# A change to a kernel

A Trainium2 kernel in Tile. Each change is traced through the code before it is run; then its result is given, and at the end why.

## The inputs

From the reference program:

~~~python
D_MODEL = 1024
BATCH = 1
SEQ = 1024
DEPTH = 1
D_MIX = D_MODEL
ATTN_HEADS = 8
ATTN_KV_HEADS = 2
ATTN_HEAD_DIM = 64
ATTN_GROUP = ATTN_HEADS // ATTN_KV_HEADS
WINDOW = 128
BLOCK = 128
N_BUCKETS = 32
MAX_DISTANCE = 128
GDN_HEADS = 4
GDN_HEAD_DIM = 128
CONV_K = 5
CHUNK = 64
N_DIR = 2
D_FF = 4 * D_MODEL
EPS = 1e-6
ATTN_Q = ATTN_HEADS * ATTN_HEAD_DIM
ATTN_KV = ATTN_KV_HEADS * ATTN_HEAD_DIM
GDN_W = GDN_HEADS * GDN_HEAD_DIM
D_IN = ATTN_Q + 2 * ATTN_KV + 4 * GDN_W + 2 * N_DIR * GDN_HEADS
SPLIT_POINTS = (ATTN_Q,
                ATTN_Q + ATTN_KV,
                ATTN_Q + 2 * ATTN_KV,
                ATTN_Q + 2 * ATTN_KV + 3 * GDN_W,
                ATTN_Q + 2 * ATTN_KV + 4 * GDN_W,
                ATTN_Q + 2 * ATTN_KV + 4 * GDN_W + N_DIR * GDN_HEADS)
N_BRANCH = 3
BRANCH_WIDTH = D_MODEL // 2
POOL_WINDOWS = (2, 4, 8, 16)
N_POOL_GROUPS = len(POOL_WINDOWS)
POOL_GROUP = BRANCH_WIDTH // N_POOL_GROUPS
CONV_K_2 = 3
SB_HEAD_DIM = 64
def setup_inputs(seed=0):
    out = dict(first_inputs(seed))
    for name, value in second_inputs(seed + 1).items():
        if name != "x":
            out[name + "_2"] = value
    return out
def setup_inputs(seed=0):
    import zlib
    import numpy as np
    out = dict(_drawn_inputs(seed))
    spreads = {}
    factors = {'norm_mix_w': 2.724,
     'attn_sink': 64.0,
     'gdn_norm_w': 4.465,
     'conv_b_2': 8.0,
     'norm_ffn_w': 8.0}
    for name, (base, spread) in spreads.items():
        noise = np.random.default_rng([zlib.crc32(name.encode()), seed]).standard_normal(out[name].shape)
        drawn = base * np.exp(spread * noise) if base else spread * noise
        out[name] = __import__('jax').numpy.asarray(drawn.astype(out[name].dtype))
    for name, factor in factors.items():
        out[name] = (out[name] * factor).astype(out[name].dtype)
    return out
~~~

## The kernel

This version passes the check below. Parts that the changes do not touch are left out, as marked.

~~~python
from contextlib import ExitStack
import numpy as np
import concourse.bass as bass
import concourse.tile as tile
from concourse import mybir
from concourse._compat import with_exitstack
F32 = mybir.dt.float32
F32R = mybir.dt.float32r
AF = mybir.ActivationFunctionType
ALU = mybir.AluOpType
AX = mybir.AxisListType
PSUM = bass.MemoryType.PSUM
DRAM = bass.MemoryType.DRAM
P = 128
T = 1024
NEG = -1e30
EPS = 1e-6
_BACK = [0, 1, 2, 3, 4, 5, 6, 7, 8, 8, 8, 8] + [9] * 4 + [10] * 7 + [11] * 9 + [12] * 14 + [13] * 18 + [14] * 27 + [15] * 38
def _bucket(rel):
    return _BACK[abs(rel)] + (16 if rel > 0 else 0)
def _constants():
    i = np.arange(P)
# ... lines 23 to 35 left out
    for u in range(512):
        r = u - 255
        if abs(r) <= 128:
            rel[_bucket(r), u] = 1.0
        else:
            rel[32:, u] = NEG
    return {"cst": np.ascontiguousarray(cst), "rel": rel}
@with_exitstack
def tile_hybrid_layers(ctx, tc, a, out):
    nc = tc.nc
    act, dve, gp, pe, sp = nc.scalar, nc.vector, nc.gpsimd, nc.tensor, nc.sync
    dma = sp.dma_start
    put = act.dma_start
    def pool(c, name, bufs=1, **k):
        k.setdefault("reuse_waits", "tile")
        return c.enter_context(tc.tile_pool(name=name, bufs=bufs, **k))
    act.preload_act_table_set("natural_log_exp_and_others")
    cp = pool(ctx, "const")
    sm = pool(ctx, "small", 4)
    wp = pool(ctx, "weights")
    tp = pool(ctx, "tmp", 4)
    pmc = ctx.enter_context(ExitStack())
    pm = [pool(pmc, "pmm", 2, space=PSUM)]
    dr = pool(ctx, "dram", 1, space=DRAM)
    def scratch(name, shape):
        return dr.tile(shape, F32, name=name, tag=name)
    def tmp(tag="t", bufs=3):
        return tp.tile([P, 512], F32, name=tag, tag=tag, bufs=bufs)
    def f32(x):
        return x.bitcast(F32)
    ident = cp.tile([P, P], F32, name="ident")
    dma(ident, a["cst"][:, 0:P])
    cc = cp.tile([P, 4], F32, name="cc")
    dve.memset(cc[:, 0:1], 1.0)
    dve.memset(cc[:, 1:2], 1.28e-10)
    dve.memset(cc[:, 2:3], -0.5)
    dve.memset(cc[:, 3:4], 0.5)
    one, c_gdn, mhalf, phalf = (cc[:, j : j + 1] for j in range(4))
    junk = cp.tile([P, 512], F32, name="junk")
    def split(H, L, src, eng=None):
        act.copy(H, src)
        (eng or dve).tensor_sub(L, src, f32(H))
    busy = [False]
    def weight(src, n=1):
        raw = wp.tile([P, 512], F32, name="raw", tag="raw", bufs=3)
        dma(raw.rearrange("p (k m) -> p k m", k=n), src.rearrange("(k p) m -> p k m", p=P))
        H, L = (wp.tile([P, 512], F32R, name=f"w{q}", tag=f"w{q}", bufs=8) for q in "hl")
        if busy[0]:
            dve.tensor_copy(H, raw)
            gp.tensor_sub(L, raw, f32(H))
        else:
            split(H, L, raw, gp)
        return H, L
    def rows(W, k, c0):
        return weight(W[k * P : (k + 1) * P, c0 : c0 + 512])
    def cols(W, c0, n, K=8):
        g = [weight(W[k * P : (k + n) * P, c0 : c0 + 512 // n], n) for k in range(0, K, n)]
        def tile_of(k, m):
            c = (k % n) * (512 // n) + m * P
            return tuple(x[:, c : c + P] for x in g[k // n])
        return tile_of
    def dense(*args, **kw):
        for _ in dense_parts(*args, **kw):
            pass
    def dense_parts(W, c0, n, acts, epi, K=8, by_half=False):
        g = cols(W, c0, n, K)
        M = 4 // n
        for m, h in [(m, h) for h in range(2) for m in range(M)] if by_half else [(m, h) for m in range(M) for h in range(2)]:
            ps = acc512()
            for k in range(K):
                mm3(ps, g(k, m), acts[k][h], k == 0, k == K - 1)
                if k < K - 1:
                    yield
            epi(m, h, ps)
            yield
    def mm3(ps, A, B, first, last, asl=slice(None), bsl=slice(None)):
        pe.matmul(ps, A[0][:, asl], B[0][:, bsl], start=first, stop=False)
        pe.matmul(ps, A[0][:, asl], B[1][:, bsl], start=False, stop=False)
        pe.matmul(ps, A[1][:, asl], B[0][:, bsl], start=False, stop=last)
    def acc512():
        return pm[0].tile([P, 512], F32, name="mm", tag="mm")
    def sigmoid(s, x):
        act.activation(s, x, AF.Exp, scale=-1.0)
        dve.tensor_scalar(s, s, 1e18, 1.0, op0=ALU.min, op1=ALU.add)
        act.activation(s, s, AF.Ln)
        act.activation(s, s, AF.Exp, scale=-1.0)
    def rstd_of(halves):
        st = sm.tile([P, 8], F32, name="st", tag="st")
        for j in range(2):
            act.activation(junk, halves[j], AF.Square, accum_out=st[:, j : j + 1])
        return rstd_from(st)
    def rstd_from(sums):
        st = sm.tile([P, 8], F32, name="st2", tag="st2")
        dve.tensor_add(st[:, 2:3], sums[:, 0:1], sums[:, 1:2])
        dve.tensor_scalar(st[:, 3:4], st[:, 2:3], 1.0 / T, EPS, op0=ALU.mult, op1=ALU.add)
        gp.tensor_tensor(st[:, 4:5], st[:, 3:4], mhalf, op=ALU.pow)
        return st[:, 4:5]
    def to_units(halves, rs, i, wb, U, banks):
        cs = slice((i % 4) * P, (i % 4) * P + P)
        for j in range(2):
            xs = tmp()
            dve.scalar_tensor_tensor(xs, halves[j], rs, wb[:, 512 * j : 512 * j + 512], op0=ALU.mult, op1=ALU.mult)
            ps = banks[j]
            for q in range(4):
                pe.transpose(ps[:, q * P : q * P + P], xs[:, q * P : q * P + P], ident)
            H, L = (u[:, :, cs] for u in U[i // 4][j])
            pq = ps.rearrange("p (k t) -> p k t", k=4)
            act.copy(H, pq)
            dve.tensor_sub(L, pq, f32(H))
    def units(pl, name):
        return [[(pl.tile([P, 4, 512], F32R, name=f"{name}h", tag=name), pl.tile([P, 4, 512], F32R, name=f"{name}l", tag=name))
                 for _ in range(2)] for _ in range(2)]
    def kts(U, n=8):
        return [[tuple(u[:, k % 4, :] for u in U[h][k // 4]) for h in range(2)] for k in range(n)]
    W1 = a["w_in"][0]
    qa_d, ka_d = scratch("qa_d", [512, T]), scratch("ka_d", [P, T])
    gk_d, gq_d, gv_d = (scratch(f"g{n}_d", [4, P, T]) for n in "kqv")
    zs_d = scratch("zs_d", [512, T])
    at_d = scratch("at_d", [8, P, 4, P])
    line_d, wide_d = scratch("line_d", [8, 512]), scratch("wide_d", [8, P, 512])
    gc_d, eg_d = scratch("gc_d", [64, P]), scratch("eg_d", [64, P])
    kv_d = scratch("kv_d", [8, 2, P, 512])
    e_d = scratch("e_d", [8, 2, P, 512])
    xbq_d = [[scratch(f"{n}{d}_d", [8, 4, P, P]) for d in range(2)] for n in ("inv", "key", "qry")]
    rb = ctx.enter_context(ExitStack())
    mk = pool(rb, "masks")
    gates = pool(rb, "gates")
    masks = mk.tile([P, 5, P], F32, name="masks")
    tri = (masks[:, 0, :], masks[:, 1, :])
    ones = masks[:, 2, :]
    neg = (masks[:, 3, :], masks[:, 4, :])
    G = {n: gates.tile([P, 2, 8, 4], F32, name=f"G{n}", tag=f"G{n}") for n in
         ("gc", "gl", "beta", "eg", "ed", "el", "br")}
    NR = gates.tile([P, 8, 4], F32, name="NR")
    R2 = gates.tile([P, 8, 4], F32, name="R2")
    SS = gates.tile([P, 8, 4], F32, name="SS")
    bc = gates.tile([P, 24], F32, name="bc")
    cw = gates.tile([P, 5, 12], F32, name="cw")
    gnw = gates.tile([P, 1], F32, name="gnw")
    pb = ctx.enter_context(ExitStack())
    pg = pool(pb, "pg", 2, space=PSUM)
    def bank():
        return pg.tile([P, 512], F32, name="g", tag="g")
    def bank2():
        return pg.tile([P, 512], F32, name="g2", tag="g2", bufs=2)
    halves = pg.tile([P, 2, 4, 64], F32, name="gi", tag="gi", bufs=1)
    by_tap = halves.rearrange("p d h c -> p (d h c)")
    def bank3():
        return pg.tile([P, 512], F32, name="g3", tag="g3", bufs=1)
    vap = pool(rb, "va")
    VA = vap.tile([P, 8, 2, 2, 64], F32R, name="VA")
    AB = vap.tile([P, 8, 16], F32, name="AB")
    sx = ctx.enter_context(ExitStack())
    xp = pool(sx, "xn", 8, side="right")
    s1 = ctx.enter_context(ExitStack())
    cvp = pool(s1, "cv", 4)
    ip = pool(s1, "inv", 1)
    up = pool(s1, "up", 2)
    def up_tile(tag, n=1, bufs=None):
        bufs = bufs or 2
        t = up.tile([P, n, 512], F32, name=tag, tag=tag, bufs=bufs)
        return t[:, 0, :] if n == 1 else t
    XU = units(xp, "xn")
    XN = kts(XU)
    wb = ip.tile([P, T], F32, name="wb", tag="U", bufs=2)
    for i in range(8):
        hx = cvp.tile([P, T + 4], F32, name="cv", tag="cv")[:, :T].rearrange("p (j c) -> p j c", j=2) if 0 < i < 5 else up_tile("e", 2)
        hv = [hx[:, j, :] for j in range(2)]
        dma(hx, a["x"][0][i * P : (i + 1) * P, :].rearrange("p (j c) -> p j c", j=2))
        if i == 0:
            dma(wb, a["norm_mix_w"][0].partition_broadcast(P))
        to_units(hv, rstd_of(hv), i, wb, XU, [bank(), bank2()])
    cur = {}
    def conv_epi(seg, dst):
        def epi(m, h, ps):
            if h == 0:
                cv = cvp.tile([P, T + 4], F32, name="cv", tag="cv")
                cur[seg, m] = cv
                gp.memset(cv[:, 0:2], 0.0)
                gp.memset(cv[:, T + 2 : T + 4], 0.0)
            cv = cur[seg, m]
            act.copy(cv[:, 2 + 512 * h : 514 + 512 * h], ps)
            if h == 0:
                return
            for hh in range(2):
                acc, s = (up_tile("tc", bufs=4) for _ in range(2))
                o = 512 * hh
                c = 4 * seg + m
                part = by_tap if seg != 1 or hh else bank3()
                if seg == 1:
                    act.activation(part, cv[:, o : o + 512], AF.Copy, scale=cw[:, 0, c : c + 1])
                else:
                    dve.tensor_scalar(part, cv[:, o : o + 512], cw[:, 0, c : c + 1], None, op0=ALU.mult)
                for t in range(1, 5):
                    dve.scalar_tensor_tensor(acc if t == 4 else part, cv[:, o + t : o + t + 512], cw[:, t, c : c + 1], part,
                                             op0=ALU.mult, op1=ALU.add)
                sigmoid(s, acc)
                gp.tensor_mul(acc, acc, s)
                put(dst[m, :, o : o + 512], acc)
        return epi
    def q_epi(m, h, ps):
        t = tmp()
        act.activation(t, ps, AF.Copy, scale=0.125)
        put(qa_d[m * P : (m + 1) * P, h * 512 : (h + 1) * 512], t)
    def k_epi(m, h, ps):
        t = up_tile("tq")
        act.copy(t, ps)
        put(ka_d[:, h * 512 : (h + 1) * 512], t)
    def kv_epi(m, h, ps):
        if m == 0:
            return k_epi(m, h, ps)
        t = up_tile("tq")
        act.copy(t, ps)
        pt = bank()
        for q in range(4):
            pe.transpose(pt[:, q * P : q * P + P], t[:, q * P : q * P + P], ident)
        v = pt.rearrange("p (i k d) -> p i k d", i=4, k=2)
        H, L = (VA[:, 4 * h : 4 * h + 4, :, s, :] for s in range(2))
        for i in range(4):
            act.copy(H[:, i], v[:, i])
            dve.tensor_sub(L[:, i], v[:, i], f32(H[:, i]))
    def ab_epi(m, h, ps):
        t = up_tile("tq")
        act.copy(t[:32], ps[:32])
        pt = bank()
        for q in range(4):
            pe.transpose(pt[:, q * 32 : q * 32 + 32], t[:32, q * P : q * P + P], ident[:32, :32])
        ab = pt[:, :P].rearrange("p (i s c) -> p i s c", i=4, s=2)
        act.copy(AB[:, 4 * h : 4 * h + 4, :], ab[:, :, 0])
        dve.tensor_add(AB[:, 4 * h : 4 * h + 4, :], AB[:, 4 * h : 4 * h + 4, :], ab[:, :, 1])
    raw = wp.tile([P, 512], F32, name="raw", tag="raw", bufs=3)
    dma(raw[:, 0:P].rearrange("p (k m) -> p k m", k=8), W1[:, 2816:2832].rearrange("(k p) m -> p k m", p=P))
    WAB = wp.tile([P, 512], F32R, name="wh", tag="wh", bufs=8)[:, 0 : 2 * P].rearrange("p (k s m) -> p k s m", k=8, s=2)
    split(WAB[:, :, 0], WAB[:, :, 1], raw[:, 0:P].rearrange("p (k m) -> p k m", k=8), gp)
    cr = tmp()
    dma(cr[:60, 0:P], a["conv_w"][0].rearrange("t (j p) -> (t j) p", p=P))
    ps = bank()
    pe.transpose(ps[:, 0:60], cr[:60, 0:P], ident[:60, :60])
    dve.tensor_copy(cw, ps[:, 0:60].rearrange("p (t j) -> p t j", t=5))
    dma(masks, a["cst"][:, P : 6 * P].rearrange("p (m c) -> p m c", c=P))
    dma(bc[:, 0:8], a["gdn_dt_bias"][0].rearrange("d h -> (d h)").partition_broadcast(P))
    dma(bc[:, 8:16], a["gdn_a_log"][0].rearrange("d h -> (d h)").partition_broadcast(P))
    dma(bc[:, 16:24], a["attn_sink"][0].partition_broadcast(P))
    dma(gnw, a["gdn_norm_w"].rearrange("o p -> p o"))
    for h in range(2):
        ps = acc512()
        for k in range(8):
            for n in range(2):
                pe.matmul(ps[:32], WAB[:, k].rearrange("p s m -> p (s m)"), XN[k][h][n], start=k + n == 0, stop=k + n == 8)
        ab_epi(0, h, ps)
    def project(c0, epi):
        for j in range(2):
            dense(W1, c0 + 256 * j, 2, XN, lambda m, h, ps, j=j: epi(2 * j + m, h, ps))
    A8 = AB[:, :, 0:8].rearrange("p c (d h) -> p d c h", d=2)
    B8 = AB[:, :, 8:16].rearrange("p c (d h) -> p d c h", d=2)
    def b24(c):
        return bc[:, c : c + 8].rearrange("p (d o h) -> p d o h", d=2, o=1).to_broadcast([P, 2, 8, 4])
    w1, w2 = G["ed"], G["el"]
    for d in range(2):
        dve.tensor_tensor(w1[:, d], A8[:, d], b24(0)[:, d], op=ALU.add)
    act.activation(w2, w1, AF.Abs)
    act.activation(w2, w2, AF.Exp, scale=-1.0)
    act.activation(w2, w2, AF.Ln, bias=one)
    dve.scalar_tensor_tensor(w1, w1, 0.0, w2, op0=ALU.max, op1=ALU.add)
    act.activation(bc[:, 8:16], bc[:, 8:16], AF.Exp)
    for d in range(2):
        dve.scalar_tensor_tensor(w1[:, d], w1[:, d], -1.0, b24(8)[:, d], op0=ALU.mult, op1=ALU.mult)
        dve.tensor_copy(w2[:, d], B8[:, d])
    sigmoid(G["beta"], w2)
    ps = bank()
    for d in range(2):
        pe.matmul(ps[:, 32 * d : 32 * d + 32], tri[d], w1[:, d].rearrange("p c h -> p (c h)"), start=True, stop=True)
    pe.matmul(ps[:, 64:128], ones, w1.rearrange("p d c h -> p (d c h)"), start=True, stop=True)
    flat = {n: G[n].rearrange("p d c h -> p (d c h)") for n in G}
    dve.tensor_copy(flat["gc"], ps[:, 0:64])
    dve.tensor_copy(flat["gl"], ps[:, 64:128])
    act.activation(flat["eg"], flat["gc"], AF.Exp)
    dve.tensor_sub(flat["ed"], flat["gl"], flat["gc"])
    act.activation(flat["ed"], flat["ed"], AF.Exp)
    act.activation(flat["el"], flat["gl"], AF.Exp)
    ps = bank()
    pe.transpose(ps[:64, :P], flat["gc"], ident)
    t = up_tile("kt")
    dve.tensor_copy(t[:64, :P], ps[:64, :P])
    put(gc_d, t[:64, :P])
    act.activation(t[:64, P : 2 * P], t[:64, :P], AF.Exp)
    put(eg_d, t[:64, P : 2 * P])
    dve.tensor_scalar(flat["eg"], flat["eg"], -1.0, None, op0=ALU.mult)
    def chunk_of(src, c, tag):
        t = up_tile(tag)
        dma(t.rearrange("p (h c) -> p h c", h=4), src[:, :, c * P : (c + 1) * P].rearrange("h p c -> p h c"))
        return t
    def hs(h):
        return slice(h * P, (h + 1) * P)
    def by_head(x):
        return x.rearrange("p (h c) -> p h c", h=4)
    project(1280, conv_epi(1, gk_d))
    for c in range(8):
        e = up_tile("e", 2)
        g4 = gc_d.rearrange("(d c h) t -> c d (h t)", d=2, c=8)[c]
        dma(e, g4.partition_broadcast(P))
        for d in range(2):
            for h in range(4):
                dve.scalar_tensor_tensor(e[:, d, hs(h)], e[:, d, hs(h)], G["gc"][:, d, c, h : h + 1], neg[d],
                                         op0=ALU.subtract, op1=ALU.min)
            act.activation(e[:, d], e[:, d], AF.Exp)
        put(e_d[c].rearrange("d i j -> i d j"), e)
    z4 = ip.tile([P, P], F32, name="z4")
    dve.tensor_scalar(z4, G["beta"][:, 0, 0, 0:1].to_broadcast([P, P]), 0.0, None, op0=ALU.mult)
    for d in range(2):
        dma(xbq_d[0][d].rearrange("c h i j -> i (c h) j"), z4.unsqueeze(1).to_broadcast([P, 32, P]))
    for c in range(8):
        kT = chunk_of(gk_d, c, "kT")
        ps = bank()
        for h in range(4):
            pe.transpose(ps[:, hs(h)], kT[:, hs(h)], ident)
        kt = up_tile("kt")
        act.copy(kt, ps)
        put(kv_d[c, 0], kt)
        for h in range(4):
            act.activation(junk[:, 0:P], kt[:, hs(h)], AF.Square, accum_out=SS[:, c, h : h + 1])
        dve.tensor_scalar(SS[:, c], SS[:, c], EPS, None, op0=ALU.add)
        dve.reciprocal(R2[:, c], SS[:, c])
        gp.tensor_tensor(NR[:, c], SS[:, c], phalf.to_broadcast([P, 4]), op=ALU.pow)
        for d in range(2):
            dve.tensor_mul(G["br"][:, d, c], G["beta"][:, d, c], R2[:, c])
        kk = bank2()
        for h in range(4):
            pe.matmul(kk[:, hs(h)], kT[:, hs(h)], kT[:, hs(h)], start=True, stop=True)
        e = up_tile("e", 2)
        dma(e, e_d[c].rearrange("d i j -> i d j"))
        b = up_tile("b", 2)
        for d in range(2):
            for h in range(4):
                dve.scalar_tensor_tensor(b[:, d, hs(h)], kk[:, hs(h)], G["br"][:, d, c, h : h + 1], e[:, d, hs(h)],
                                         op0=ALU.mult, op1=ALU.mult)
            put(xbq_d[1][d][c].rearrange("h i j -> i h j"), by_head(b[:, d]))
    for d in range(2):
        U = ip.tile([P, 32, 32], F32, name="U", tag="U", bufs=2)
        X = ip.tile([P, 32, 32], F32, name="X", tag="X", bufs=2)
        M = ip.tile([P, 31, 31], F32, name="M", tag="M", bufs=2)
        for b in range(4):
            r = slice(32 * b, 32 * b + 32)
            dma(U[r], xbq_d[1][d].rearrange("c h i j -> (c h) i j")[:, r, r])
        dve.tensor_scalar(U, U, -1.0, None, op0=ALU.mult)
        gp.memset(X, 0.0)
        gp.memset(X.rearrange("p i j -> p (i j)")[:, 0:1024:33], 1.0)
        for s in range(1, 32):
            i = 31 - s if d == 0 else s
            r = slice(i + 1, 32) if d == 0 else slice(0, i)
            m = M.rearrange("p a b -> p (a b)")[:, : s * s].rearrange("p (a b) -> p a b", a=s)
            dve.tensor_tensor(m, U[:, i, r].unsqueeze(1).to_broadcast([P, s, s]),
                                             X[:, r, r].rearrange("p j c -> p c j"), op=ALU.mult)
            dve.tensor_reduce(X[:, i, r], m, axis=AX.X, op=ALU.add)
        for b in range(4):
            r = slice(32 * b, 32 * b + 32)
            dma(xbq_d[0][d].rearrange("c h i j -> (c h) i j")[:, r, r], X[r])
    dense(W1, 512, 2, XN, kv_epi, by_half=True)
    rbt = tmp()
    dma(rbt[:32, 0:8], a["rel_bias"])
    oh = tmp()
    dma(oh[:32], a["rel"][0:32])
    ps = bank()
    pe.matmul(ps[:8, :], rbt[:32, 0:8], oh[:32], start=True, stop=True)
    ml = tmp()
    dma(ml[:8], a["rel"][32:40])
    dve.tensor_add(ml[:8], ps[:8, :], ml[:8])
    put(line_d, ml[:8])
    dma(wide_d, line_d.unsqueeze(1).to_broadcast([8, P, 512]))
    def z_epi(m, h, ps):
        t = tmp()
        act.copy(t, ps)
        put(zs_d[m * P : (m + 1) * P, h * 512 : (h + 1) * 512], t)
    PV, PQ, PZ, PA = (1792, conv_epi(2, gv_d)), (768, conv_epi(0, gq_d)), (2304, z_epi), (0, q_epi)
    project(*PV)
    for c in (0, 7, 1, 6, 2, 5, 3, 4):
        vT = chunk_of(gv_d, c, "kT")
        ps = bank3()
        for h in range(4):
            pe.transpose(ps[:, hs(h)], vT[:, hs(h)], ident)
        t = up_tile("kt")
        for h in range(4):
            act.activation(t[:, hs(h)], ps[:, hs(h)], AF.Copy, scale=NR[:, c, h : h + 1])
        put(kv_d[c, 1], t)
    project(*PQ)
    for c in (0, 7, 1, 6, 2, 5, 3, 4):
        kT, qT = chunk_of(gk_d, c, "kT"), chunk_of(gq_d, c, "qT")
        ps = bank2()
        for h in range(4):
            pe.matmul(ps[:, hs(h)], kT[:, hs(h)], qT[:, hs(h)], start=True, stop=True)
        e = up_tile("e", 2)
        dma(e, e_d[c].rearrange("d i j -> i d j"))
        for d in range(2):
            for h in range(4):
                dve.scalar_tensor_tensor(e[:, d, hs(h)], ps[:, hs(h)], G["br"][:, d, c, h : h + 1], e[:, d, hs(h)],
                                         op0=ALU.mult, op1=ALU.mult)
            put(xbq_d[2][d][c].rearrange("h i j -> i h j"), by_head(e[:, d]))
    s1.close()
    s2 = ctx.enter_context(ExitStack())
    xb = pool(s2, "xb", 3)
    ut = pool(s2, "ut", 6)
    ld = pool(s2, "ld", 3)
    stp = pool(s2, "state", 4)
    op = pool(s2, "o", 8)
    def ldt(tag="l1", bufs=None):
        return ld.tile([P, 512], F32, name=tag, tag=tag, bufs=bufs)
    def utt():
        return ut.tile([P, 512], F32, name="ut", tag="ut")
    def scaled(eng, o, x, g):
        eng.tensor_tensor(o.rearrange("p (h c) -> p h c", h=4), x.rearrange("p (h c) -> p h c", h=4),
                          g.unsqueeze(2).to_broadcast([P, 4, P]), op=ALU.mult)
    state = [None, None]
    OC = {}
    def chunk(step, d):
        return step if d == 0 else 7 - step
    inv = {}
    def invert(step, d):
        c = chunk(step, d)
        Xt, Bt = (xb.tile([P, 512], F32, name=n, tag=n, bufs=b) for n, b in (("X", XB), ("B", 3)))
        for n, t in enumerate((Xt, Bt)):
            dma(by_head(t), xbq_d[n][d][c].rearrange("h i j -> i h j"))
        X, B = by_head(Xt), by_head(Bt)
        Tt = by_head(utt())
        dve.transpose(Tt, X)
        a, b = d, 1 - d
        def blocks(x, n, q):
            return x.rearrange("p h (r q c) -> p h r q c", q=2, c=n)[:, :, :, q]
        ps = halves[:, d]
        for h in range(4):
            pe.matmul(ps[:, h], B[:, h], blocks(Tt, 32, a)[:, h], start=True, stop=True)
        Qs = by_head(utt())
        gp.memset(blocks(Qs, 32, b), 0.0)
        act.copy(blocks(Qs, 32, a), ps.rearrange("p h (r c) -> p h r c", r=2))
        yield
        p2 = halves[:, d]
        for h in range(4):
            pe.matmul(p2[:, h], Qs[:, h], blocks(X, 32, b)[:, h], start=True, stop=True)
        for n in range(2):
            r = slice(64 * n + 32 * a, 64 * n + 32 * a + 32)
            cs = slice(64 * n + 32 * b, 64 * n + 32 * b + 32)
            dve.tensor_sub(X[r, :, cs], X[r, :, cs], p2[r, :, 32 * n : 32 * n + 32])
            if n == d:
                dve.transpose(Tt[cs, :, r], X[r, :, cs])
        yield
        ra, rb = slice(64 * a, 64 * a + 64), slice(64 * b, 64 * b + 64)
        ps = halves[:, d]
        for h in range(4):
            pe.matmul(ps[:, h], B[:, h], Tt[:, h, ra], start=True, stop=True)
        Qs = by_head(utt())
        gp.memset(Qs[:, :, rb], 0.0)
        act.copy(Qs[:, :, ra], ps)
        yield
        p2 = halves[:, d]
        for h in range(4):
            pe.matmul(p2[:, h], Qs[:, h], X[:, h, rb], start=True, stop=True)
        dve.tensor_sub(X[ra, :, rb], X[ra, :, rb], p2[ra])
        inv[step, d] = X
    def advance(step, d):
        c = chunk(step, d)
        X = inv.pop((step, d))
        KQt = ldt("KQ", KV)
        KQ = by_head(KQt)
        dma(KQ, xbq_d[2][d][c].rearrange("h i j -> i h j"))
        kv = ld.tile([P, 2, 512], F32, name="kv", tag="kv", bufs=KV)
        dma(kv, kv_d[c].rearrange("n i j -> i n j"))
        k, v = kv[:, 0, :], kv[:, 1, :]
        S = state[d]
        if step < 7:
            dve.tensor_mul(G["ed"][:, d, c], G["ed"][:, d, c], G["br"][:, d, c])
            scaled(gp, k, k, G["ed"][:, d, c])
        if S is not None:
            kT, gr, qT = (ldt(n, KV) for n in ("kT", "gr", "qT"))
            dma(by_head(kT), gk_d[:, :, c * P : (c + 1) * P].rearrange("h p c -> p h c"))
            dma(gr, eg_d.rearrange("(d c h) t -> d c (h t)", d=2, c=8)[d, c].partition_broadcast(P))
            dma(by_head(qT), gq_d[:, :, c * P : (c + 1) * P].rearrange("h p c -> p h c"))
# ... lines 511 to 519 left out
        ps = bank2()
# ... lines 521 to 525 left out
        if step < 7:
# ... lines 527 to 529 left out
            S2 = stp.tile([P, 512], F32, name="S", tag="S")
            if S is None:
                dve.tensor_copy(S2, ps)
            else:
                for h in range(4):
                    dve.scalar_tensor_tensor(S2[:, hs(h)], S[:, hs(h)], G["el"][:, d, c, h : h + 1], ps[:, hs(h)],
# ... lines 536 to 538 left out
        ps = bank2()
# ... lines 540 to 543 left out
        if c not in OC:
            OC[c] = op.tile([P, 512], F32, name="oc", tag="oc")
            act.copy(OC[c], ps)
        else:
            dve.tensor_add(OC[c], OC[c], ps)
    def both(stage, step):
        runs = [stage(step, d) for d in range(2)]
        while runs:
            runs = [r for r in runs if next(r, True) is None]
    XB, KV, LOOK = 6, 2, 2
    for t in range(8 + LOOK):
        if t >= LOOK:
            both(advance, t - LOOK)
        if t < 8:
            both(invert, t)
    project(*PA)
    project(*PZ)
    sx.close()
    s3 = ctx.enter_context(ExitStack())
    ap_ = pool(s3, "attn", side="right")
    for kv in range(2):
        bias = ap_.tile([P, 4, 384], F32, name="bias", tag="bias")
        w = wide_d[4 * kv : 4 * kv + 4]
        dma(bias, bass.AP(w.tensor, w.offset + 127, [[511, P], [P * 512, 4], [1, 384]]))
        KH, KL = (ap_.tile([P, T], F32R, name="KH", tag="KH", bufs=2) for _ in range(2))
        KR = ap_.tile([P, 4, 384], F32, name="KR", tag="S", bufs=3).rearrange("p a b -> p (a b)")[:, :T]
# ... lines 570 to 572 left out
        for n in range(8):
            j0, j1 = (P if n == 0 else 0), (256 if n == 7 else 384)
            nk = j1 - j0
            t0 = (n - 1) * P + j0
            R = ap_.tile([P, 512], F32, name="R", tag="R", bufs=1)
# ... lines 578 to 580 left out
            Q = ap_.tile([P, 512], F32R, name="Q", tag="Q", bufs=2)
            act.copy(Q, R)
            gp.tensor_sub(Q[64:], R[64:], f32(Q[64:]))
            st = sm.tile([P, 24], F32, name="sa", tag="sa")
            S = ap_.tile([P, 4, 384], F32, name="S", tag="S", bufs=3)
            for h in range(4):
                ps = acc512()
                pe.matmul(ps[:, :nk], Q[:, hs(h)], KH[:, t0 : t0 + nk], start=True, stop=False)
                pe.matmul(ps[:, :nk], Q[:, hs(h)], KL[:, t0 : t0 + nk], start=False, stop=True)
# ... lines 590 to 601 left out
            if n % 2:
                for h in range(4):
                    act.activation(S[:, h, :nk], S[:, h, :nk], AF.Copy, scale=st[:, 20 + h : 21 + h])
            else:
                gp.tensor_tensor(S[:, :, :nk], S[:, :, :nk], st[:, 20:24].unsqueeze(2).to_broadcast([P, 4, nk]), op=ALU.mult)
            po = bank3()
            nb = nk // P
            for b in range(nb):
# ... lines 610 to 612 left out
                H, L = (ap_.tile([P, 512], F32R, name="PT", tag="PT", bufs=4) for _ in range(2))
# ... lines 614 to 629 left out
    WO = a["w_out"][0]
    Hs = {}
    for n in range(2):
        g = [rows(WO, k, 512 * n) for k in range(4)]
        for i in range(8):
            raw = gu.tile([P, 512], F32, name="ar", tag="ar", bufs=2)
            dma(raw, at_d[i].rearrange("p k q -> p (k q)"))
            u = gu.tile([P, 512], F32R, name="auh", tag="gu"), gu.tile([P, 512], F32R, name="aul", tag="gu")
            split(u[0], u[1], raw)
            ps = acc512()
            for k in range(4):
                mm3(ps, u, g[k], k == 0, k == 3, asl=hs(k))
            xr = tmp()
            dma(xr, a["x"][0][i * P : (i + 1) * P, n * 512 : (n + 1) * 512])
            Hs[i, n] = hp.tile([P, 512], F32, name="h", tag="h")
# ... lines 645 to 647 left out
    for c in order:
        o = OC[c]
        qT = gu.tile([P, 512], F32, name="l1", tag="l1")
        dma(qT.rearrange("p (h c) -> p h c", h=4), gq_d[:, :, c * P : (c + 1) * P].rearrange("h p c -> p h c"))
        zt = gu.tile([P, 512], F32, name="l1", tag="l1")
        dma(zt.rearrange("p (h c) -> p h c", h=4), zs_d[:, c * P : (c + 1) * P].rearrange("(h p) c -> p h c", h=4))
        act.activation(qT, qT, AF.Square, scale=0.128)
        zg = gu.tile([P, 512], F32, name="l1", tag="l1")
        sigmoid(zg, zt)
        gp.tensor_mul(zt, zt, zg)
        s = gu.tile([P, 512], F32, name="l1", tag="l1")
        act.activation(s, o, AF.Square)
        gp.tensor_add(s, s, qT)
        ps = bank()
        pe.matmul(ps, ones, s, start=True, stop=True)
        act.activation(s, ps, AF.Ln, bias=c_gdn, scale=1.0 / P)
# ... lines 664 to 666 left out
        u = gu.tile([P, 512], F32R, name="guh", tag="gu"), gu.tile([P, 512], F32R, name="gul", tag="gu")
        split(u[0], u[1], o)
        for n in range(2):
            ps = acc512()
            for k in range(4):
                mm3(ps, u, g[n][k], k == 0, k == 3, asl=hs(k))
            dve.tensor_add(Hs[c, n], Hs[c, n], ps)
    s4.close()
# ... lines 675 to 688 left out
    def normw(v):
        w = wbp.tile([P, 1024], F32, name="wb", tag="wb")
        dma(w, v.partition_broadcast(P))
        return w
    wb = normw(a["norm_ffn_w"][0])
    HU = units(xup, "u")
    HN = kts(HU)
    for p, i in enumerate(order):
        hv = [Hs[i, 0], Hs[i, 1]]
        to_units(hv, rstd_of(hv), p, wb, HU, [pt.tile([P, 512], F32, name="g", tag="g") for _ in range(2)])
    F1, F2 = a["w_ffn_in"][0], a["w_ffn_out"][0]
    for c in range(8):
        D = {}
        def f1_epi(m, h, ps):
            t = tmp()
            act.activation(t, ps, AF.Relu)
            act.activation(t, t, AF.Square)
            D[m, h] = tuple(hid.tile([P, 512], F32R, name="hid", tag="hid") for _ in range(2))
            split(*D[m, h], t)
        if c == 0:
            dense(F1, 0, 1, HN, f1_epi, by_half=True)
        else:
            for j in range(2):
                dense(F1, 512 * c + 256 * j, 2, HN, lambda m, h, ps, j=j: f1_epi(2 * j + m, h, ps))
        g = [[rows(F2, 4 * c + k, 512 * n) for k in range(4)] for n in range(2)]
        for n, p in [(n, p) for n in range(2) for p in range(8)] if c < 7 else [(n, p) for p in range(8) for n in range(2)]:
            ps = acc512()
            for k in range(4):
                mm3(ps, D[k, p // 4], g[n][k], k == 0, k == 3, asl=hs(p % 4))
            dve.tensor_add(Hs[order[p], n], Hs[order[p], n], ps)
        if c == 6:
            wf = normw(a["norm_final_w"])
    wg = wbp.tile([P, 1024], F32, name="wg", tag="wg")
    dma(wg, a["pre_norm_g_2"][0].partition_broadcast(P))
    HU = units(xup, "u")
    HH = kts(HU)
    for i in order:
# ... lines 726 to 730 left out
        to_units(hv, rstd_of(hv), i, wg, HU, [pt.tile([P, 512], F32, name="g", tag="g") for _ in range(2)])
    BLOCK = [(slice(0, 96), slice(0, 96)), (slice(96, 97), slice(P - 1, P)), (slice(97, P), slice(96, P - 1))]
    g = []
    for k in range(8):
        raw = wp.tile([P, 512], F32, name="raw", tag="raw", bufs=3)
        dma(raw, W2[k * P : (k + 1) * P, 4096:4608])
        g.append(tuple(hid.tile([P, 512], F32R, name="hid", tag="hid") for _ in range(2)))
        split(*g[k], raw, gp)
    for i in order:
        ps = acc512()
        for k in range(8):
            mm3(ps, HH[k][i // 4], g[k], k == 0, k == 7, asl=hs(i % 4))
        t = tmp()
        act.copy(t, ps)
# ... lines 745 to 759 left out
    sm2 = cp2.tile([P, 2, P], F32, name="sm2")
    dma(sm2, a["cst"][:, 6 * P : 8 * P].rearrange("p (m c) -> p m c", c=P))
    upto = cp2.tile([P, P], F32R, name="upto")
    act.copy(upto, sm2[:, 0])
    neg2 = sm2[:, 1]
    cnt = cp2.tile([P, 4, 16], F32, name="cnt")
    dma(cnt, a["cst"][:, 8 * P : 8 * P + 64].rearrange("p (g c) -> p g c", c=16))
    cw2 = cp2.tile([P, 3, 4], F32, name="cw2")
    dma(cw2, a["conv_w_2"][0].rearrange("t (j p) -> p t j", p=P))
    cb2 = cp2.tile([P, 4], F32, name="cb2")
    dma(cb2, a["conv_b_2"][0].rearrange("(j p) -> p j", p=P))
    psc = cp2.tile([P, 4], F32, name="psc")
    dma(psc, a["pool_scale_2"][0].rearrange("(j p) -> p j", p=P))
    def mt(tag="mx", bufs=4):
        return mx.tile([P, 512], F32, name=tag, tag=tag, bufs=bufs)
    pwr = mt()
    dma(pwr.rearrange("p (g d) -> p g d", g=4), a["pool_w_2"][0].rearrange("g c d -> c g d"))
    PW = tuple(cp2.tile([P, 512], F32R, name=f"PW{n}") for n in "hl")
    split(*PW, pwr)
    def s_epi(dst, scale, m0):
        def epi(m, h, ps):
            t = tmp()
            if dst is sk_d:
                for to, fr in BLOCK:
                    act.copy(t.rearrange("p (b c) -> p b c", b=4)[:, :, to], ps.rearrange("p (b c) -> p b c", b=4)[:, :, fr])
            else:
                act.activation(t, ps, AF.Copy, scale=scale)
            put(dst[(m0 + m) * P : (m0 + m + 1) * P, 512 * h : 512 * h + 512], t)
        return epi
# ... lines 789 to 792 left out
    def ct(name, dt=F32, bufs=2):
        return ch.tile([P, 512], dt, name=name, tag=name, bufs=bufs)
    heads, queries = {}, {}
    def prepare(hd, half):
        r = slice(64 * hd, 64 * hd + 64)
        if hd not in heads:
            K = kq.tile([P, T], F32R, name="K", tag="K", bufs=2)
            V = kq.tile([P, 8, 2, 64], F32R, name="V", tag="V", bufs=2)
            heads[hd] = K, V
            for n in range(2):
                c = slice(512 * n, 512 * n + 512)
                R = tmp()
# ... lines 805 to 813 left out
        R = tmp()
        for s in range(2):
            dma(R[64 * s : 64 * s + 64], sq_d[r, 512 * half : 512 * half + 512])
        Q = [kq.tile([P, 512], F32R, name="Q", tag=f"Q{n}", bufs=3) for n in range(2)]
        split(*Q, R, gp)
        queries[hd, half] = Q
    def stream(hd, half):
# ... lines 821 to 824 left out
        N = len(kbs)
        cut = [slice(max(0, P * kb - 512 * half), 512) for kb in kbs]
        st = {}
        def logits(j):
            kb, cs = kbs[j], cut[j]
            l = pl.tile([P, 512], F32, name="l", tag="l")
# ... lines 831 to 844 left out
        def closing(j):
            (u, e), cs = st[j], cut[j]
            if j:
                cp = cut[j - 1]
                dve.tensor_sub(e[96:97, cp], e[96:97, cp], Sb[0][0:1, cp])
            eH, eL = ct("eh", F32R, EB), ct("el", F32R, EB)
            dve.tensor_copy(eH[:, cs], e[:, cs])
            dve.tensor_sub(eL[:, cs], e[:, cs], f32(eH[:, cs]))
            st[j] = u, (eH, eL)
        def sums(j):
            Sb[0] = pS.tile([P, 512], F32, name="S", tag="S")
            for n, x in enumerate(st[j][1]):
                pe.matmul(Sb[0][:, cut[j]], upto, x[:, cut[j]], start=n == 0, stop=n == 1)
        def weights(j):
            u, cs = st[j][0], cut[j]
            dve.tensor_add(u[:, cs], u[:, cs], Sb[0][:, cs])
            act.activation(u[:, cs], u[:, cs], AF.Exp)
            uH, uL = ct("uh", F32R), ct("ul", F32R)
            dve.tensor_copy(uH[:, cs], u[:, cs])
            gp.tensor_sub(uL[:, cs], u[:, cs], f32(uH[:, cs]))
            st[j] = st[j] + ((uH, uL),)
        def values(j):
            for x in st.pop(j)[2]:
                pe.matmul(Ob[:, cut[j]], V[:, kbs[j]].rearrange("p s d -> p (s d)"), x[:, cut[j]], start=False, stop=True,
                          skip_group_check=True)
# ... lines 870 to 873 left out
        for j in range(1, N + 1):
# ... lines 875 to 878 left out
            if j == 2:
                Ob = pO.tile([P, 512], F32, name="O", tag="O")
# ... lines 881 to 891 left out
    FILL, EB = (0, 1), 3
# ... lines 893 to 904 left out
    def gated(ps, y, dst, scale=None):
        x = mt()
        sigmoid(x, ps)
        dve.tensor_mul(x, x, ps)
        if scale is not None:
            dve.scalar_tensor_tensor(x, y, scale, x, op0=ALU.mult, op1=ALU.mult)
        elif y is not None:
            gp.tensor_mul(x, x, y)
        put(dst, x)
    AHEAD, LEAD, SPARE = 8, 24, 24
    ga_d = scratch("ga_d", [AHEAD * P, T])
    def others():
        for q in range(4):
            w, before_, pooled = 2 << q, {}, {}
            def pv_epi(m, h, ps, q=q, w=w, prev=before_, pooled=pooled):
                v = mx.tile([P, 528], F32, name="v", tag="v", bufs=2)
                if h == 0:
                    gp.memset(v[:, 0:16], 0.0)
                else:
                    gp.tensor_copy(v[:, 0:16], prev[0][:, 512:528])
                act.copy(v[:, 16:], ps)
                prev[h] = v
                s, b = v, 1
                while b < w:
                    f = 16 - (w - 2 * b)
                    n = mx.tile([P, 528], F32, name="sums", tag="sums", bufs=2)
# ... lines 931 to 934 left out
                if h == 0:
                    z = sm.tile([P, 16], F32, name="z16", tag="z16")
# ... lines 937 to 939 left out
            def pg_epi(m, h, ps, q=q, pooled=pooled):
                H, L = (mx.tile([P, 512], F32R, name="pool", tag=f"p{n}", bufs=1) for n in "HL")
                split(H, L, pooled[h])
                pp = acc512()
                mm3(pp, PW, (H, L), True, True, asl=hs(q))
                gated(ps, pp, y_d[0][q * P : (q + 1) * P, 512 * h : 512 * h + 512], psc[:, q : q + 1])
            yield from dense_parts(W2, q * P, 4, HH, pv_epi)
            def sg_epi(m, h, ps, q=q):
                gated(ps, None, sg_d[q * P : (q + 1) * P, 512 * h : 512 * h + 512])
            yield from dense_parts(W2, 4608 + q * P, 4, HH, sg_epi)
            yield from dense_parts(W2, 512 + q * P, 4, HH, pg_epi)
        for j in range(4):
            X, Z, Y = {}, {}, {}
            def cx_epi(m, h, ps, X=X):
                X[h] = mt()
                act.copy(X[h], ps)
            def cc_epi(m, h, ps, j=j, X=X, Z=Z, Y=Y):
                z = mx.tile([P, 528], F32, name="z", tag="v", bufs=2)
                if h == 0:
                    gp.memset(z[:, 0:16], 0.0)
                else:
                    gp.tensor_copy(z[:, 0:16], Z[0][:, 512:528])
                Z[h] = z
                dve.tensor_mul(z[:, 16:], ps, X[h])
                y = Y[h] = mt()
                dve.tensor_scalar(y, z[:, 14:526], cw2[:, 0, j : j + 1], cb2[:, j : j + 1], op0=ALU.mult, op1=ALU.add)
                for t in range(1, 3):
                    dve.scalar_tensor_tensor(y, z[:, 14 + t : 526 + t], cw2[:, t, j : j + 1], y, op0=ALU.mult, op1=ALU.add)
            def cb_epi(m, h, ps, Y=Y):
                dve.tensor_mul(Y[h], Y[h], ps)
            def cg_epi(m, h, ps, j=j, Y=Y):
                gated(ps, Y[h], y_d[1][j * P : (j + 1) * P, 512 * h : 512 * h + 512])
# ... lines 972 to 974 left out
            def ga_epi(_, h, ps, m=m):
                x = mt()
                sigmoid(x, ps)
                put(ga_d[m * P : (m + 1) * P, 512 * h : 512 * h + 512], x)
# ... lines 979 to 997 left out
    A = {}
    for n in range(3):
        Y = {}
        for h in range(2):
            for k in range(4):
                raw = gt.tile([P, 512], F32, name="yr", tag="yr", bufs=2)
                dma(raw, y_d[n][k * P : (k + 1) * P, 512 * h : 512 * h + 512])
                if n == 2:
                    raw2 = gt.tile([P, 512], F32, name="yr", tag="yr", bufs=2)
                    dma(raw2, sg_d[k * P : (k + 1) * P, 512 * h : 512 * h + 512])
                    gp.tensor_mul(raw, raw, raw2)
                Y[k, h] = tuple(yp.tile([P, 512], F32R, name="y", tag="y", bufs=20) for _ in range(2))
                split(*Y[k, h], raw)
        for m in range(8):
            ahead = n == 0 and m < AHEAD
            gw = None if ahead else cols(W2, 5120 + 1024 * n + P * m, 4)
            bw = cols(a["w_branch_2"][0][n], P * m, 4, K=4)
            for h in range(2):
                s = gt.tile([P, 512], F32, name="s", tag="s", bufs=4)
                if ahead:
                    dma(s, ga_d[m * P : (m + 1) * P, 512 * h : 512 * h + 512])
                else:
                    ps = acc512()
                    for k in range(8):
                        mm3(ps, gw(k, 0), HH[k][h], k == 0, k == 7)
                    sigmoid(s, ps)
                ps = acc512()
                for k in range(4):
                    mm3(ps, bw(k, 0), Y[k, h], k == 0, k == 3)
                if n == 0:
                    A[m, h] = ac.tile([P, 512], F32, name="a", tag="a")
                    dve.tensor_mul(A[m, h], ps, s)
                else:
                    dve.tensor_mul(s, ps, s)
                    gp.tensor_add(A[m, h], A[m, h], s)
    MU = units(xup, "u")
    MG = kts(MU)
# ... lines 1035 to 1039 left out
    wb = fo.tile([P, 1024], F32, name="wb")
    dma(wb, a["post_norm_g_2"][0].partition_broadcast(P))
    zst = fo.tile([P, 8, 2], F32, name="zst")
    Z = {}
    for n in range(2):
        g = [rows(a["w_out_2"][0], k, 512 * n) for k in range(8)]
        for i in range(8):
            ps = acc512()
            for k in range(8):
                mm3(ps, MG[k][i // 4], g[k], k == 0, k == 7, asl=hs(i % 4))
            act.activation(junk, ps, AF.Square, accum_out=zst[:, i, n : n + 1])
            if n == 0:
                Z[i] = fo.tile([P, 512], F32, name="z", tag="z", bufs=8)
# ... lines 1053 to 1055 left out
            xr = fo.tile([P, 1024], F32, name="xr", tag="xr", bufs=4)
            dma(xr, x2_d[i * P : (i + 1) * P, :])
            for q, eng in ((0, gp), (1, dve)):
                c = slice(512 * q, 512 * q + 512)
                dve.scalar_tensor_tensor(Z[i] if q == 0 else ps, Z[i] if q == 0 else ps, rs, wb[:, c], op0=ALU.mult, op1=ALU.mult)
                eng.tensor_add(xr[:, c], xr[:, c], Z[i] if q == 0 else ps)
                if i == 7:
                    dma(out[0, i * P : (i + 1) * P, c], xr[:, c])
            if i < 7:
                dma(out[0, i * P : (i + 1) * P, :], xr)
_INS = ["x", "norm_mix_w", "w_in", "rel_bias", "attn_sink", "conv_w", "gdn_a_log", "gdn_dt_bias", "gdn_norm_w",
        "w_out", "norm_ffn_w", "w_ffn_in", "w_ffn_out", "norm_final_w", "pre_norm_g_2", "w_in_2", "pool_w_2",
        "pool_scale_2", "conv_w_2", "conv_b_2", "w_branch_2", "w_out_2", "post_norm_g_2"]
def kernel(**inputs):
# ... lines 1070 to 1077 left out
    for name, v in arrays.items():
        aps[name[3:]] = nc.dram_tensor(name, v.shape, mybir.dt.from_np(v.dtype), kind="ExternalInput").ap()
    out = nc.dram_tensor("out_0", (1, T, 1024), F32, kind="ExternalOutput").ap()
# ... lines 1081 to 1085 left out
~~~

## The check

Each version is built for the chip and then run in the instruction-level simulator with its race detector on. The run must end, and the outputs must be finite and agree with the reference within bounds. A version can fail by a data race, a semaphore race, a deadlock, NaN or inf, wrong values, a read of memory that it has not written, or a refusal by the build. The simulator fills memory that was never written with NaN and refuses most reads of bytes that still belong to an earlier tile. Tile gives a tile its slot at its first write; tiles of one tag take their slots in the order in which the code first writes them, while other ready work may be reordered; a deadlock over slots is found when the kernel is built.

## Change 1, to the kernel above

~~~diff
--- before.py
+++ after.py
@@ -198,13 +198,15 @@
     XU = units(xp, "xn")
     XN = kts(XU)
     wb = ip.tile([P, T], F32, name="wb", tag="U", bufs=2)
-    for i in range(8):
-        hx = cvp.tile([P, T + 4], F32, name="cv", tag="cv")[:, :T].rearrange("p (j c) -> p j c", j=2) if 0 < i < 5 else up_tile("e", 2)
+    def first_norm(i):
+        hx = cvp.tile([P, T + 4], F32, name="cv", tag="cv")[:, :T].rearrange("p (j c) -> p j c", j=2) if 0 < i < 4 else up_tile("e", 2)
         hv = [hx[:, j, :] for j in range(2)]
         dma(hx, a["x"][0][i * P : (i + 1) * P, :].rearrange("p (j c) -> p j c", j=2))
         if i == 0:
             dma(wb, a["norm_mix_w"][0].partition_broadcast(P))
         to_units(hv, rstd_of(hv), i, wb, XU, [bank(), bank2()])
+    for i in range(4):
+        first_norm(i)
     cur = {}
     def conv_epi(seg, dst):
         def epi(m, h, ps):
@@ -277,7 +279,19 @@
     dma(bc[:, 8:16], a["gdn_a_log"][0].rearrange("d h -> (d h)").partition_broadcast(P))
     dma(bc[:, 16:24], a["attn_sink"][0].partition_broadcast(P))
     dma(gnw, a["gdn_norm_w"].rearrange("o p -> p o"))
+    GK = [cols(W1, 1280 + 256 * j, 2) for j in range(2)]
+    k_conv = conv_epi(1, gk_d)
+    def key_part(j, m, h):
+        ps = acc512()
+        for k in range(8):
+            mm3(ps, GK[j](k, m), XN[k][h], k == 0, k == 7)
+        k_conv(2 * j + m, h, ps)
     for h in range(2):
+        if h:
+            for j in range(2):
+                for m in range(2):
+                    key_part(j, m, 0)
+                    first_norm(4 + 2 * j + m)
         ps = acc512()
         for k in range(8):
             for n in range(2):
@@ -329,8 +343,10 @@
         return slice(h * P, (h + 1) * P)
     def by_head(x):
         return x.rearrange("p (h c) -> p h c", h=4)
-    project(1280, conv_epi(1, gk_d))
-    for c in range(8):
+    for j in range(2):
+        for m in range(2):
+            key_part(j, m, 1)
+    def decay(c):
         e = up_tile("e", 2)
         g4 = gc_d.rearrange("(d c h) t -> c d (h t)", d=2, c=8)[c]
         dma(e, g4.partition_broadcast(P))
@@ -340,6 +356,8 @@
                                          op0=ALU.subtract, op1=ALU.min)
             act.activation(e[:, d], e[:, d], AF.Exp)
         put(e_d[c].rearrange("d i j -> i d j"), e)
+        return e
+    decays = {0: decay(0)}
     z4 = ip.tile([P, P], F32, name="z4")
     dve.tensor_scalar(z4, G["beta"][:, 0, 0, 0:1].to_broadcast([P, P]), 0.0, None, op0=ALU.mult)
     for d in range(2):
@@ -362,8 +380,9 @@
         kk = bank2()
         for h in range(4):
             pe.matmul(kk[:, hs(h)], kT[:, hs(h)], kT[:, hs(h)], start=True, stop=True)
-        e = up_tile("e", 2)
-        dma(e, e_d[c].rearrange("d i j -> i d j"))
+        e = decays.pop(c)
+        if c < 7:
+            decays[c + 1] = decay(c + 1)
         b = up_tile("b", 2)
         for d in range(2):
             for h in range(4):
~~~

### Trace

1. The hunks, in order.
 - Hunk 1: the first-norm loop becomes `first_norm(i)`. It touches tag "cv" (4 slots, now used for i = 1..3) and tag "e" (2 slots, now i = 0, 4..7). Only i = 0..3 run at this point. `wb` (tag "U", 2 slots) lives longer.
 - Hunk 2: `GK` loads two `cols` groups up front, touching tags "raw" (3), "wh" (8), "wl" (8). `key_part` uses PSUM tag "mm" (2), `XN`, and tag "cv" through `k_conv`. Between the two trips of the `ab` loop run four `key_part(j, m, 0)` and `first_norm(4..7)`.
 - Hunk 3: `project(1280, ...)` becomes four `key_part(j, m, 1)`. The decay loop becomes `decay(c)`, which returns its tile.
 - Hunk 4: `decay(0)` is called before `z4`.
 - Hunk 5: the reload of `e` from `e_d[c]` goes. `decays.pop(c)` is used, and `decay(c + 1)` is issued before `b`.

2. Hunk 1, tag "cv". Tiles in code order: i = 1, 2, 3 take slots 0..2; `key_part(0,0,0)` takes slot 3, and the next three key tiles take the slots of i = 1..3. Those tiles are last read by `to_units` and `rstd_of` in `first_norm(1..3)`, which need nothing later. The four key tiles then live together until `key_part(j, m, 1)`, as `cur[seg, m] = cv` is set at h = 0 and read at h = 1. That is exactly 4 slots, and no other "cv" tile is asked for before the value convolution. This fits.

3. Hunk 1, tag "e". i = 0, 4, 5, 6, 7 share two slots of [P, 2, 512]. Each is loaded by `dma(hx, ...)` and finished inside its own call, so slots rotate. `hx` is written by DMA before `rstd_of` reads it, for both slot kinds. `wb` is loaded at i = 0 and read by all eight calls; the second "U" slot serves `U` for d = 0, while d = 1 comes after all norms. No cycle here.

4. Does `XN[k][0]` hold data when `key_part(j, m, 0)` reads it? `to_units` writes `U[i // 4][j]`, so i = 0..3 fill half 0 of all eight k. The h = 0 parts read only `XN[k][0]`, all written. `first_norm(4..7)` fills half 1, and the h = 1 `ab` matmuls follow. Closed by `U[i // 4][j]`.

5. Hunk 2, the weight slots. `cols(W, c0, n, K=8)` runs `for k in range(0, K, n)`: with n = 2, k = 0, 2, 4, 6, hence four `weight` calls, each making one "wh" and one "wl" tile. For j = 0 and 1 that is 8 "wh" and 8 "wl". "wl" has 8 slots, so it fits. On "wh", an earlier tile exists:
 `WAB = wp.tile([P, 512], F32R, name="wh", tag="wh", bufs=8)`.
 It is first written by `split(WAB[:, :, 0], ...)`, before `GK`. In first-write order, "wh" is therefore WAB, GK[0] groups 0..3, GK[1] groups 0..2 (8 slots full), then GK[1] group 3, the ninth.

6. Question: can any of the eight be released before the ninth is needed? GK[0] is read again in `key_part(0, m, 1)`, and GK[1] in `key_part(1, m, 1)`, all after the `ab` loop. WAB is last read by the h = 1 trip of `pe.matmul(ps[:32], WAB[:, k]..., XN[k][h][n], ...)`, which stands after all four `key_part(j, m, 0)`. The ninth is read by `mm3(ps, GK[j](k, m), ...)` at j = 1, k = 6 and 7, inside `key_part(1, 0, 0)`. So in code order the ninth is needed before WAB is free.

7. Other ready work may be reordered, so could the scheduler run the h = 1 `ab` matmuls early and free WAB? They write an `acc512()` tile, tag "mm", with 2 slots, and tiles of one tag are first written in code order. "mm" sequence: `ab` h = 0, key (0,0,0), (0,1,0), (1,0,0), (1,1,0), `ab` h = 1, then the h = 1 key parts.
 - `ab` h = 0 reads WAB and `XN[k][0]`; it completes, and `ab_epi` frees its bank.
 - key (0,0,0) and (0,1,0) need only GK[0]; they complete through `act.copy(cv[...], ps)`.
 - key (1,0,0) takes one "mm" slot; its k = 0..5 use GK[1] groups 0..2, but k = 6 needs group 3, which has no slot. The accumulation cannot close and `epi` cannot read it, so the slot stays held.
 - key (1,1,0) can take the other slot in the same way, and stops at its k = 6.
 - `ab` h = 1 is the next "mm" tile. It must wait for a slot, and even with one free would have to come after (1,0,0) and (1,1,0).

 With two slots and two unfinished tiles ahead of it, `ab` h = 1 never starts its matmuls.

8. The cycle therefore is: GK[1] group 3 "wh" write → release of WAB → `ab` h = 1 matmuls → an "mm" slot → completion of key (1,0,0) or (1,1,0) → the read of GK[1] group 3. The GK[0] route is no escape: `key_part(0, m, 1)` uses "mm" tiles later still in the sequence. The cause is not the interleaving of `first_norm`: those use tags "g" and "g2" and can all finish.

9. Does the passing code have this pressure? There `project(1280, ...)` stood after the whole `ab` loop, so WAB's last reader preceded every weight group's use. For j = 0 and 1, eight tiles followed WAB, but the eighth could wait for WAB, whose `ab` h = 1 "mm" tile came earlier. The count of 9 tiles was harmless for that reason, and the reordering removes it.

10. Hunk 3. `key_part(j, m, 1)` runs `conv_epi` at h = 1, which reads `cw`; it is written by `dve.tensor_copy(cw, ...)` before `GK`. `gk_d` is written for each m before `chunk_of(gk_d, c, "kT")`. Names `XN`, `k_conv`, `GK` are bound in the enclosing function. Nothing new.

11. Hunks 4 and 5. "e" tiles: `decay(0)` takes one slot. In trip c = 0, `decay(1)` takes the second while `decays.pop(0)` is read by the `b` products. In trip 1, `decay(2)` waits for e(0), whose last readers are the `put(e_d[...])` and the products of trip 0, both earlier. At c = 7 no new tile is made. At most two live, 2 slots, so this closes. `e` is not overwritten between its `put` and the products, which write `b`. `e_d` is still filled for the query loop.

12. Weighing: every other moved access is covered. The "wh" cycle is fixed by the slot counts 8 and 2 and by code order, so no schedule avoids it; it is met while the kernel is built. The left-out lines do not touch "wh" or "mm" between WAB and the end of the `ab` loop, since that stretch is printed. The forecast is a deadlock over slots.

Verdict before the run: it deadlocks (chance of passing: 4 in 100).

### Result

The version deadlocked.

~~~text
DeadlockException: Deadlock detected!
Tile cv_1603 (needed by I-1604, InstMemset from kernel.py::216) is waiting for a slot of tag 'cv' (without tag= or offset=, a tile's tag is its name) of pool 'cv' (bufs=4); all of that tag's slots are held by cv_373, cv_429, cv_485, cv_541.
Tile wh_318 (needed by I-320, InstTensorCopy from kernel.py::76) is waiting for a slot of tag 'wh' (without tag= or offset=, a tile's tag is its name) of pool 'weights' (bufs=8); all of that tag's slots are held by wh_261, wh_276, wh_282, wh_288, wh_294, wh_300, wh_306, wh_312.
Tile raw_1395 (needed by I-1396, InstDMACopy from kernel.py::81) is waiting for a slot of tag 'raw' (without tag= or offset=, a tile's tag is its name) of pool 'weights' (bufs=3); all of that tag's slots are held by raw_1383, raw_1389, raw_316.
Tile g3_712 (needed by I-713, InstActivation from kernel.py::228) is waiting for a slot of tag 'g3' (without tag= or offset=, a tile's tag is its name) of pool 'pg' (bufs=1); all of that tag's slots are held by g3_659.
Tile mm_572 (needed by I-573, InstMatmult from kernel.py::298) is waiting for a slot of tag 'mm' (without tag= or offset=, a tile's tag is its name) of pool 'pmm' (bufs=2); all of that tag's slots are held by mm_460, mm_516.
If the tiles on a line above must be live at the same time, raise bufs= for their tag or give some of them another tag.
  line 1100, in kernel: with tile.TileContext(nc, schedule_with_timeline_sim=True) as tc:
~~~

## Trying a fix

Steps 5 to 8 found it: `wh_318`, the ninth "wh" tile, waits behind `WAB` (`wh_261`) and seven held `GK` tiles, while `mm_572`, the h = 1 `ab` bank, waits behind the unfinished `mm_460` and `mm_516`. `WAB` needs a slot outside "wh".

~~~diff
--- before.py
+++ after.py
@@ -268,5 +268,5 @@
     raw = wp.tile([P, 512], F32, name="raw", tag="raw", bufs=3)
     dma(raw[:, 0:P].rearrange("p (k m) -> p k m", k=8), W1[:, 2816:2832].rearrange("(k p) m -> p k m", p=P))
-    WAB = wp.tile([P, 512], F32R, name="wh", tag="wh", bufs=8)[:, 0 : 2 * P].rearrange("p (k s m) -> p k s m", k=8, s=2)
+    WAB = ip.tile([P, 2 * P], F32R, name="WAB", tag="M", bufs=2).rearrange("p (k s m) -> p k s m", k=8, s=2)
     split(WAB[:, :, 0], WAB[:, :, 1], raw[:, 0:P].rearrange("p (k m) -> p k m", k=8), gp)
     cr = tmp()
~~~

The eight `GK` tiles now fill "wh" exactly, so keys (1,0,0) and (1,1,0) can finish and free "mm" for the h = 1 `ab` matmuls. `WAB` takes 1024 bytes of a 3844-byte "M" slot, so no space is added; `M` for d = 0 has the other slot, and d = 1 comes after `WAB` is done. The risks are the mixed dtypes under one tag and a second fault in the moved norms or decays, whose slot counts close. Chance of passing: 88 in 100.

The patched version passed the check.

The run confirms that with `WAB` outside "wh" the build finds its slots and the outputs agree; the patched version was not run on a chip. The patch cures the fault and keeps every line of the change. It gives up only a free slot: one `M` tile now follows `WAB` in tag "M". Tag "X" of the same pool, also with two slots, is another place, untried.

## Why change 1 failed

The deciding rule, that tiles of one tag are first written in code order, comes from the check's description. It keeps the h = 1 `ab` bank behind the key banks, so no reordering frees `WAB` early. Before the change `project(1280, ...)` stood after the whole `ab` loop, so `WAB` had its last reader before any weight group that could wait for its slot was used.

On a chip. The build stops while the instructions are being ordered, so no program exists and nothing reaches a chip.

The trace in hindsight. Steps 5 to 8 decided it, and they hold: the message prints the wait on "wh" and the wait on "mm". The clearance of "cv" in step 2 stands as well, since that tag stalls only behind the cycle of step 8, and the patched version passed with its slots unchanged. The trace did not discuss the "g3" tag or count the live tiles of "raw", which the message also lists; both stalled behind the same cycle. The deciding steps did not rest on left-out lines.

To carry over. When weight tiles are loaded ahead and their uses are split around another tile's last read, count every tile of that tag still live, the odd one included. If they outnumber the slots, check that the last reader of the tile to be released does not wait, through a PSUM slot or otherwise, for work that needs the missing weight.
